# A change to a kernel

A Trainium2 kernel in Tile for eight cores. Each change is traced through the code before it is run; then its result is given, and at the end why.

## The reference

~~~python
import jax, jax.numpy as jnp
from jax import lax
import numpy as np
D_MODEL = 2048
BATCH = 1
SEQ = 256
DEPTH = 1
D_FF = 5632
FFN_RES_SCALE = 0.5
FOURIER_WIDTH = D_MODEL // 2
FOURIER_GROUPS = 4
FOURIER_GROUP_DIM = FOURIER_WIDTH // FOURIER_GROUPS
LRU_WIDTH = D_MODEL // 2
LRU_HEADS = 8
LRU_HEAD_DIM = LRU_WIDTH // LRU_HEADS
LRU_C = 8.0
N_DIRECTIONS = 2
CONV_WIDTH = 4
CONV_PAD_LEFT = 2
CONV_PAD_RIGHT = CONV_WIDTH - 1 - CONV_PAD_LEFT
N_BRANCHES = 2
IN_WIDTH = FOURIER_WIDTH + 2 * LRU_WIDTH + N_BRANCHES * D_MODEL
RMS_EPS = 1e-6
kernel_name = 'hybrid_fnet_rglru_macaron_encoder'
def rms_norm(x, g):
    xf = x.astype(jnp.float32)
    y = xf * lax.rsqrt(jnp.mean(xf * xf, axis=-1, keepdims=True) + RMS_EPS)
    return (y * g.astype(jnp.float32)).astype(x.dtype)
def swiglu(h, w_gate, w_up, w_down):
    return (jax.nn.silu(h @ w_gate) * (h @ w_up)) @ w_down
def fourier_mix(z):
    b, s, _ = z.shape
    zg = z.astype(jnp.float32).reshape(b, s, FOURIER_GROUPS, FOURIER_GROUP_DIM)
    y = jnp.fft.fft2(zg, axes=(1, 3), norm='ortho').real
    return y.reshape(b, s, FOURIER_WIDTH).astype(z.dtype)
def centred_dwconv(v, w, bias):
    s = v.shape[1]
    vp = jnp.pad(v, ((0, 0), (CONV_PAD_LEFT, CONV_PAD_RIGHT), (0, 0)))
    out = vp[:, 0:s] * w[0]
    for k in range(1, CONV_WIDTH):
        out = out + vp[:, k:k + s] * w[k]
    return out + bias
def _combine(left, right):
    a_l, b_l = left
    a_r, b_r = right
    return a_l * a_r, a_r * b_l + b_r
def linear_scan(a, u, reverse):
    _, h = lax.associative_scan(_combine, (a, u), axis=1, reverse=reverse)
    return h
def rglru_bidir(v, wa, ba, wx, bx, lam):
    b, s, _ = v.shape
    vh = v.reshape(b, s, LRU_HEADS, LRU_HEAD_DIM)
    r = jax.nn.sigmoid((jnp.einsum('bshi,dhij->dbshj', vh, wa) + ba[:, None, None]).astype(jnp.float32))
    i = jax.nn.sigmoid((jnp.einsum('bshi,dhij->dbshj', vh, wx) + bx[:, None, None]).astype(jnp.float32))
    log_a = -LRU_C * r * jax.nn.softplus(-lam.astype(jnp.float32))[:, None, None]
    a = jnp.exp(log_a)
    u = jnp.sqrt(-jnp.expm1(2.0 * log_a)) * i * vh.astype(jnp.float32)[None]
    h = linear_scan(a[0], u[0], reverse=False) + linear_scan(a[1], u[1], reverse=True)
    return h.reshape(b, s, LRU_WIDTH).astype(v.dtype)
def setup_float32(seed: int = 0) -> dict:
    key = jax.random.key(0)
    ks = jax.random.split(key, 24)
    L, D, F = DEPTH, D_MODEL, D_FF
    H, Hd = LRU_HEADS, LRU_HEAD_DIM
    def nrm(k, shape, fan_in):
        return jax.random.normal(k, shape, jnp.float32) * (fan_in ** -0.5)
    def gain(k, shape):
        return 1.0 + 0.01 * jax.random.normal(k, shape, jnp.float32)
    def bias(k, shape):
        return 0.01 * jax.random.normal(k, shape, jnp.float32)
    a_c = jax.random.uniform(ks[14], (L, N_DIRECTIONS, H, Hd), jnp.float32, 0.9, 0.999)
    s_lam = a_c ** (1.0 / LRU_C)
    lru_lambda = jnp.log(s_lam) - jnp.log1p(-s_lam)
    return {
        'x': jax.random.normal(ks[0], (BATCH, SEQ, D), jnp.float32),
        'ffn1_norm': gain(ks[1], (L, D)),
        'ffn1_w_gate': nrm(ks[2], (L, D, F), D),
        'ffn1_w_up': nrm(ks[3], (L, D, F), D),
        'ffn1_w_down': nrm(ks[4], (L, F, D), F),
        'mix_norm': gain(ks[5], (L, D)),
        'w_in': nrm(ks[6], (L, D, IN_WIDTH), D),
        'b_gates': bias(ks[7], (L, N_BRANCHES, D)),
        'conv_w': nrm(ks[8], (L, CONV_WIDTH, LRU_WIDTH), CONV_WIDTH),
        'conv_b': bias(ks[9], (L, LRU_WIDTH)),
        'lru_wa': nrm(ks[10], (L, N_DIRECTIONS, H, Hd, Hd), Hd),
        'lru_ba': bias(ks[11], (L, N_DIRECTIONS, H, Hd)),
        'lru_wx': nrm(ks[12], (L, N_DIRECTIONS, H, Hd, Hd), Hd),
        'lru_bx': bias(ks[13], (L, N_DIRECTIONS, H, Hd)),
        'lru_lambda': lru_lambda,
        'proj_a': nrm(ks[15], (L, FOURIER_WIDTH, D), FOURIER_WIDTH),
        'proj_b': nrm(ks[16], (L, LRU_WIDTH, D), LRU_WIDTH),
        'w_out': nrm(ks[17], (L, D, D), D),
        'ffn2_norm': gain(ks[18], (L, D)),
        'ffn2_w_gate': nrm(ks[19], (L, D, F), D),
        'ffn2_w_up': nrm(ks[20], (L, D, F), D),
        'ffn2_w_down': nrm(ks[21], (L, F, D), F),
        'final_norm': gain(ks[22], (D,)),
    }
def reference_float32(x, ffn1_norm, ffn1_w_gate, ffn1_w_up, ffn1_w_down, mix_norm, w_in, b_gates,
              conv_w, conv_b, lru_wa, lru_ba, lru_wx, lru_bx, lru_lambda, proj_a, proj_b, w_out,
              ffn2_norm, ffn2_w_gate, ffn2_w_up, ffn2_w_down, final_norm):
    b, s, _ = x.shape
    split_points = [FOURIER_WIDTH, FOURIER_WIDTH + LRU_WIDTH, FOURIER_WIDTH + 2 * LRU_WIDTH]
    for l in range(DEPTH):
        h = rms_norm(x, ffn1_norm[l])
        x = x + FFN_RES_SCALE * swiglu(h, ffn1_w_gate[l], ffn1_w_up[l], ffn1_w_down[l])
        u = rms_norm(x, mix_norm[l])
        z = u @ w_in[l]
        z_four, z_rec, z_gelu, z_gates = jnp.split(z, split_points, axis=-1)
        gates = jax.nn.sigmoid(z_gates.reshape(b, s, N_BRANCHES, D_MODEL) + b_gates[l])
        y_a = fourier_mix(z_four) @ proj_a[l]
        v = centred_dwconv(z_rec, conv_w[l], conv_b[l])
        y_rec = rglru_bidir(v, lru_wa[l], lru_ba[l], lru_wx[l], lru_bx[l], lru_lambda[l])
        y_b = (y_rec * jax.nn.gelu(z_gelu)) @ proj_b[l]
        merged = gates[:, :, 0, :] * y_a + gates[:, :, 1, :] * y_b
        x = x + merged @ w_out[l]
        h = rms_norm(x, ffn2_norm[l])
        x = x + FFN_RES_SCALE * swiglu(h, ffn2_w_gate[l], ffn2_w_up[l], ffn2_w_down[l])
    return rms_norm(x, final_norm)
_drawn_inputs = setup_float32
def setup_float32(seed=0):
    import zlib
    import numpy as np
    out = dict(_drawn_inputs(seed))
    spreads = {}
    factors = {'ffn1_norm': 8.0,
     'mix_norm': 23.437,
     'b_gates': 46.238,
     'lru_ba': 64.0,
     'lru_bx': 53.038,
     'ffn2_norm': 63.893,
     'final_norm': 32.016,
     'conv_b': 8.0}
    for name, (base, spread) in spreads.items():
        noise = np.random.default_rng([zlib.crc32(name.encode()), seed]).standard_normal(out[name].shape)
        drawn = base * np.exp(spread * noise) if base else spread * noise
        out[name] = __import__('jax').numpy.asarray(drawn.astype(out[name].dtype))
    for name, factor in factors.items():
        out[name] = (out[name] * factor).astype(out[name].dtype)
    return out
def setup_inputs():
    return {k: jnp.asarray(v).astype(jnp.bfloat16) for k, v in setup_float32(0).items()}
def reference(**inputs):
    out = reference_float32(**{k: v.astype(jnp.float32) for k, v in inputs.items()})
    return jax.tree.map(lambda v: v.astype(jnp.bfloat16), out)
~~~

## The kernel

This version passes the check below.

~~~python
import numpy as np
from concourse import mybir, bass
from concourse.masks import make_identity
BF = mybir.dt.bfloat16
F32 = mybir.dt.float32
AF = mybir.ActivationFunctionType
OP = mybir.AluOpType
AX = mybir.AxisListType
ET = mybir.EngineType
G8 = [list(range(8))]
D = 2048
P = 128
T = 256
F = 704
EPS = 1e-6
def input_shard_spec():
    s = ("core_a", "core_b", "hbm")
    spec = {k: (None, None, s) for k in (
        "ffn1_w_gate", "ffn1_w_up", "ffn1_w_down", "ffn2_w_gate", "ffn2_w_up", "ffn2_w_down",
        "proj_a", "proj_b", "w_out", "b_gates", "conv_w")}
    for k in ("lru_wa", "lru_wx"):
        spec[k] = (None, None, s, None, None)
    for k in ("lru_ba", "lru_bx", "lru_lambda"):
        spec[k] = (None, None, s, None)
    for k in ("mix_norm", "ffn2_norm", "conv_b"):
        spec[k] = (None, s)
    spec["final_norm"] = (s,)
    return spec
def _dft():
    n = np.arange(256)
    ang = 2.0 * np.pi * ((n[:, None] * n[None, :]) % 256) / 256.0
    c = (np.cos(ang) / 16.0).astype(np.float32)
    s = (np.sin(ang) / 16.0).astype(np.float32)
    return c, s
def kernel(tc, ins, outs):
    nc = tc.nc
    V, S, PE, PO, SP = nc.vector, nc.scalar, nc.tensor, nc.gpsimd, nc.sync
    pid = nc.partition_id()
    import ml_dtypes
    c, s = _dft()
    cs_np = np.concatenate([c, s], axis=1).astype(ml_dtypes.bfloat16)
    cg_np = np.stack([c, -s], axis=0).astype(ml_dtypes.bfloat16)
    cs_dram = nc.inline_tensor(cs_np, name="dft_seq")
    cg_dram = nc.inline_tensor(cg_np, name="dft_grp")
    from contextlib import ExitStack
    es = ExitStack()
    with es:
        pool = lambda name, **k: es.enter_context(tc.tile_pool(name=name, **k))
        es.enter_context(tc.manual_schedule(engines={ET.PE, ET.SP, ET.Pool, ET.Activation, ET.DVE}))
        cst = pool("cst", bufs=1)
        wp = pool("wp", bufs=1)
        rp = pool("rp", bufs=1)
        ps = pool("ps", bufs=6, space=bass.MemoryType.PSUM)
        pt = pool("pt", bufs=2, space=bass.MemoryType.PSUM)
        tmp = pool("tmp", bufs=2)
        ep_cm = tc.tile_pool(name="early", bufs=1)
        ep = ep_cm.__enter__()
        def mm(shape=(P, 512), dt=F32):
            return ps.tile([P, 512], F32, name="mm", tag="mm")
        xn = ep.tile([P, 2, D], BF, name="xn")
        junkt = wp.tile([P, 2, D], BF, name="junk", tag="wi")
        junk, junk2 = junkt[:, 0, :], junkt[:, 1, :]
        xv = ins["x"][0].rearrange("(t p) c -> p t c", p=P)
        for q in range(4):
            SP.dma_start(out=xn[:, :, q * 512:(q + 1) * 512], in_=xv[:, :, q * 512:(q + 1) * 512])
        g1row = cst.tile([16, P], BF, name="g1row")
        S.dma_start(out=g1row[:], in_=ins["ffn1_norm"].rearrange("o (k p) -> (o k) p", p=P))
        warm = ep.tile([P, 512], BF, name="warm")
        V.memset(warm[:], 0.0)
        idf = cst.tile([P, P], F32, name="idf")
        make_identity(nc, idf[:])
        idb = cst.tile([P, P], BF, name="idb")
        V.tensor_copy(idb[:], idf[:])
        onf = cst.tile([P, P], F32, name="onf")
        V.memset(onf[:], 1.0)
        onb = cst.tile([P, 1], BF, name="onb")
        V.memset(onb[:], 1.0)
        mhalf = cst.tile([P, 2], F32, name="mhalf")
        V.memset(mhalf[:], -0.5)
        m3 = [mm() for _ in range(3)]
        for _ in range(8):
            PE.matmul(m3[0][:], lhsT=warm[:, 0:128], rhs=warm[:], start=True, stop=True)
        wq, small = [], []
        depth = [4]
        def wdma(out, in_):
            b = SP.dma_start(out=out, in_=in_)
            if len(wq) >= depth[0]:
                tc.add_manual_dep(b.ins, wq[-depth[0]].ins.name,
                                  mybir.DependencyInfo(mybir.DependencyClass.Sync, mybir.DependencyReason.DATA),
                                  reason="bounded queue")
            wq.append(b)
            if len(wq) >= 25:
                for _ in range(2 if len(small) > 6 else 1 if len(wq) > 38 and small else 0):
                    small.pop(0)()
        prow = cst.tile([32, P], BF, name="prow")
        V.memset(prow[:], 0.0)
        rows = {}
        nrow = 0
        def prm(name, ap, n):
            nonlocal nrow
            small.append(lambda o=prow[nrow:nrow + n, :], i=ap: SP.dma_start(out=o, in_=i))
            rows[name] = nrow
            nrow += n
        prm("gm", ins["mix_norm"].rearrange("o (k p) -> (o k) p", p=P), 2)
        prm("g2", ins["ffn2_norm"].rearrange("o (k p) -> (o k) p", p=P), 2)
        prm("bg", ins["b_gates"][0].rearrange("b (k p) -> b k p", p=P), 4)
        prm("cw", ins["conv_w"][0], 4)
        prm("cb", ins["conv_b"][:, :], 1)
        prm("ba", ins["lru_ba"][0, :, 0, :], 2)
        prm("bx", ins["lru_bx"][0, :, 0, :], 2)
        prm("lam", ins["lru_lambda"][0, :, 0, :], 2)
        xr = ep.tile([P, 2, 256], BF, name="xr")
        small.append(lambda: SP.dma_start(out=xr[:], in_=xv[:, :, bass.ds(pid * 256, 256)]))
        lw = cst.tile([P, 4, P], BF, name="lw")
        small.append(lambda: SP.dma_start(out=lw[:, 0:2, :], in_=ins["lru_wa"][0, :, 0].rearrange("d i j -> i d j")))
        small.append(lambda: SP.dma_start(out=lw[:, 2:4, :], in_=ins["lru_wx"][0, :, 0].rearrange("d i j -> i d j")))
        cs = cst.tile([P, 2, 512], BF, name="cs")
        small.append(lambda: SP.dma_start(out=cs[:], in_=cs_dram[:, :].rearrange("(t p) f -> p t f", p=P)))
        cg = cst.tile([P, 2, 2, P], BF, name="cg")
        for z in range(2):
            small.append(lambda z=z: SP.dma_start(out=cg[:, z], in_=cg_dram[z].rearrange("(t p) f -> p t f", p=P)[:, :, bass.ds((pid % 2) * 128, 128)]))
        gF = cst.tile([P, 256], BF, name="gF")
        small.append(lambda: SP.dma_start(out=gF[:], in_=ins["final_norm"][:].unsqueeze(0).to_broadcast([P, 256])))
        win = ins["w_in"][0].rearrange("(k p) f -> p k f", p=P)
        def wv(name):
            return ins[name][0].rearrange("(k p) f -> p k f", p=P)
        def load_gu(pre):
            g, u = wv(pre + "_w_gate"), wv(pre + "_w_up")
            g1 = wp.tile([P, 16, 2, 384], BF, name="gu_a", tag="gu_a")
            g2 = wp.tile([P, 16, 704], BF, name="gu_b", tag="gu_b")
            n = 2 if pre == "ffn1" else 4
            for k in range(0, 16, n):
                wdma(out=g1[:, k:k + n, 0, :], in_=g[:, k:k + n, 0:384])
                wdma(out=g1[:, k:k + n, 1, :], in_=u[:, k:k + n, 0:384])
            for k in range(0, 16, 4):
                wdma(out=g2[:, k:k + 4, 0:320], in_=g[:, k:k + 4, 384:704])
                wdma(out=g2[:, k:k + 4, 384:704], in_=u[:, k:k + 4, 384:704])
            return g1, g2
        def tail_copy(g2):
            for k in (0, 8):
                PO.tensor_copy(g2[:, k:k + 8, 320:384], g2[:, k:k + 8, 640:704])
        dt_tail = cst.tile([P, 8, 256], BF, name="dt_tail")
        def load_down(pre, tag):
            w = ins[pre + "_w_down"][0].rearrange("(r f) c -> f r c", f=F)
            d = wp.tile([P, 5, 8, 256], BF, name="dwn", tag=tag)
            for j in (0, 1, 2, 3):
                for h in (0, 4):
                    wdma(out=d[:, j, h:h + 4, :], in_=w[j * 128:j * 128 + 128, h:h + 4, :])
            wdma(out=dt_tail[0:64, :, :], in_=w[640:704, :, :])
            for j in (4,):
                for h in (0, 4):
                    wdma(out=d[:, j, h:h + 4, :], in_=w[j * 128:j * 128 + 128, h:h + 4, :])
            return d
        gu1 = load_gu("ffn1")
        dn1 = load_down("ffn1", "dn")
        H1 = [rp.tile([P, 8, 256], BF, name=f"h1_{j}", tag=f"h{j}") for j in range(6)]
        X1 = [rp.tile([P, 8, 2, 128], BF, name=f"x1_{h}", tag=f"xg{h}") for h in range(2)]
        Q1 = [rp.tile([P, 8], F32, name=f"q1_{h}", tag=f"q{h}") for h in range(2)]
        Q2 = [rp.tile([P, 8], F32, name=f"q2_{h}") for h in range(2)]
        Q3 = [rp.tile([P, 8], F32, name=f"q3_{h}") for h in range(2)]
        YF = rp.tile([P, 8, 256], BF, name="yf", tag="y0")
        YB = rp.tile([P, 8, 256], BF, name="yb", tag="y1")
        MG = [rp.tile([P, 8, 2, 128], BF, name=f"mg{h}", tag=f"mg{h}") for h in range(2)]
        pg = pt.tile([P, 512], F32, name="tr", tag="tr")
        pgb = pg[:].bitcast(BF)
        PE.transpose(pgb[:, 0:16], g1row[:, :], idb[0:16, 0:16])
        g1T = cst.tile([P, 16], F32, name="g1T")
        V.tensor_copy(g1T[:], pgb[:, 0:16])
        xT = ep.tile([P, 16, T], BF, name="xT")
        def x_pair(k2):
            if k2 % 5 < 2:
                t_ = pt.tile([P, 512], F32, name="tr", tag="tr")
            else:
                t_ = mm()
            tb = t_[:].bitcast(BF)
            for kk in range(2):
                for t in range(2):
                    k = 2 * k2 + kk
                    PE.transpose(tb[:, kk * 256 + t * 128:kk * 256 + t * 128 + 128], xn[:, t, k * 128:(k + 1) * 128], idb[:])
            V.tensor_scalar_mul(xT[:, 2 * k2, :], tb[:, 0:256], g1T[:, 2 * k2:2 * k2 + 1])
            S.activation(xT[:, 2 * k2 + 1, :], tb[:, 256:512], AF.Copy, scale=g1T[:, 2 * k2 + 1:2 * k2 + 2])
        def gu3(ks):
            for k in ks:
                for m in range(3):
                    for w in range(2):
                        PE.matmul(m3[m][:, w * 256:w * 256 + 256], lhsT=gu1[0][:, k, w, m * 128:(m + 1) * 128], rhs=xT[:, k, :],
                                  start=(k == 0 and w == 0), stop=(k == 15 and w == 1))
        for k2 in range(4):
            x_pair(k2)
        gu3(range(0, 4))
        x_pair(4)
        x_pair(5)
        gu3(range(4, 8))
        x_pair(6)
        x_pair(7)
        q0 = cst.tile([P, 2], F32, name="q0")
        S.activation(junk, xn[:, 0, :], AF.Square, accum_out=q0[:, 0:1])
        V.scalar_tensor_tensor(junk2, xn[:, 1, :], 1.0, xn[:, 1, :], OP.mult, OP.mult, accum_out=q0[:, 1:2])
        wi = wp.tile([P, 16, 1024], BF, name="wi", tag="wi")
        OZR, OZF, OZG, OGT = 0, 128, 384, 512
        for k in (0, 8):
            wdma(out=wi[:, k:k + 8, OZR:OZR + 128], in_=win[:, k:k + 8, bass.ds(pid * 128 + 1024, 128)])
        for k in range(0, 16, 4):
            wdma(out=wi[:, k:k + 4, OZF:OZF + 256], in_=win[:, k:k + 4, bass.ds((pid // 2) * 256, 256)])
        for k in (0, 8):
            wdma(out=wi[:, k:k + 8, OZG:OZG + 128], in_=win[:, k:k + 8, bass.ds(pid * 128 + 2048, 128)])
        for b in range(2):
            for k in range(0, 16, 4):
                wdma(out=wi[:, k:k + 4, OGT + b * 256:OGT + b * 256 + 256],
                             in_=win[:, k:k + 4, bass.ds(pid * 256 + 3072 + b * 2048, 256)])
        def rstd_of(q, n):
            v = tmp.tile([P, 2], F32, name="rv", tag="rv")
            V.tensor_scalar(v[:, 0:n], q, 1.0 / D, EPS, OP.mult, OP.add)
            r = cst.tile([P, 2], F32, name=f"rs{len(rs_list)}", tag=f"rs{len(rs_list)}")
            PO.tensor_tensor(r[:, 0:n], v[:, 0:n], mhalf[:, 0:n], OP.pow)
            rs_list.append(r)
            return r
        rs_list = []
        def bcast_rows(r, cols, R, offs):
            t_ = pt.tile([P, 512], F32, name="tr", tag="tr")
            for i, (cc_, o) in enumerate(zip(cols, offs)):
                dg = tmp.tile([P, P], F32, name="dg", tag="dg")
                V.tensor_scalar_mul(dg[:], idf[:], r[:, cc_:cc_ + 1])
                PE.matmul(t_[:, i * 128:i * 128 + 128], lhsT=onf[:], rhs=dg[:], start=(i == 0), stop=(i == len(cols) - 1))
            V.tensor_copy(R[:, offs[0]:offs[0] + 128 * len(cols)], t_[:, 0:128 * len(cols)])
        r0 = rstd_of(q0[:, 0:2], 2)
        R1 = cst.tile([P, T], F32, name="R1")
        def gu_evac(pst, R, n, dst):
            b = tmp.tile([P, 2, 256], F32, name="gus", tag="gus")
            V.tensor_tensor(b[:, :, 0:n], pst, R.unsqueeze(1).to_broadcast([P, 2, n]), OP.mult)
            sg = tmp.tile([P, 256], F32, name="sg", tag="sg")
            S.activation(sg[:, 0:n], b[:, 0, 0:n], AF.Silu)
            V.tensor_tensor(dst, sg[:, 0:n], b[:, 1, 0:n], OP.mult)
        def tail_evac(pst, R, n, dst):
            b = tmp.tile([P, 2, 256], F32, name="gus", tag="gus")
            V.tensor_tensor(b[0:64, 0, 0:n], pst[0:64], R[0:64], OP.mult)
            V.tensor_tensor(b[0:64, 1, 0:n], pst[64:128], R[64:128], OP.mult)
            sg = tmp.tile([P, 256], F32, name="sg", tag="sg")
            S.activation(sg[0:64, 0:n], b[0:64, 0, 0:n], AF.Silu)
            V.tensor_tensor(dst[0:64], sg[0:64, 0:n], b[0:64, 1, 0:n], OP.mult)
        V.memset(dt_tail[64:128], 0.0)
        hl = cst.tile([P, 6, T], BF, name="hl", tag="hl")
        V.memset(hl[64:128, 5, :], 0.0)
        cc_cm = tc.collective(replica_groups=G8, shared_outs=[t[:] for t in H1 + X1 + Q1 + Q2 + Q3 + [YF, YB] + MG], sems=34)
        cc = cc_cm.__enter__()
        semi = [0]
        def ag(dst, src, pat="R p f -> S p R f"):
            sem = cc.sems[semi[0]]
            semi[0] += 1
            inc = cc.remote_dma_broadcast_einops(dst, src, remote_sem=sem, repeat=pat)
            cc.wait_inc(sem, inc, acquire=[dst])
        gu3(range(8, 14))
        bcast_rows(r0, (0, 1), R1, (0, 128))
        gu3(range(14, 16))
        for m in range(3):
            gu_evac(m3[m][:].rearrange("p (w t) -> p w t", w=2), R1[:], T, hl[:, m, :])
            ag(H1[m][:], hl[:, m, :])
        tail_copy(gu1[1])
        def gu1_tile(m):
            pm_ = mm()
            for k in range(16):
                for w in range(2):
                    PE.matmul(pm_[:, w * 256:w * 256 + 256], lhsT=gu1[1][:, k, w * 384 + (m - 3) * 128:w * 384 + (m - 2) * 128], rhs=xT[:, k, :],
                              start=(k == 0 and w == 0), stop=(k == 15 and w == 1))
            gu_evac(pm_[:].rearrange("p (w t) -> p w t", w=2), R1[:], T, hl[:, m, :])
            ag(H1[m][:], hl[:, m, :])
        gu1_tile(3)
        tl = mm()
        for k in range(16):
            PE.matmul(tl[:, 0:256], lhsT=gu1[1][:, k, 256:384], rhs=xT[:, k, :], start=(k == 0), stop=(k == 15))
        tail_evac(tl[:, 0:256], R1[:], T, hl[:, 5, :])
        ag(H1[5][:], hl[:, 5, :])
        gu1_tile(4)
        def dweight(d, j, r, lo, n):
            if j < 5:
                return d[:, j, r, lo:lo + n]
            return dt_tail[:, r, lo:lo + n]
        JO = (0, 1, 2, 3, 5, 4)
        x1 = cst.tile([P, 2, T], F32, name="x1")
        x2 = cst.tile([P, 2, T], F32, name="x2")
        x1g = cst.tile([P, 2, T], F32, name="x1g")
        def finish_shard(acc, half, res, resg, xnew, g05):
            hs = slice(half * 128, half * 128 + 128)
            a3 = acc[:, 0:256].rearrange("p (d t) -> p d t", d=2)
            xg = tmp.tile([P, 2, 128], BF, name="xg", tag="xg")
            for d in range(2):
                V.scalar_tensor_tensor(xg[:, d, :], a3[:, d], g05[:, d:d + 1], resg[:, d, hs], OP.mult, OP.add)
            V.scalar_tensor_tensor(xnew[:, :, hs], a3, 0.5, res[:, :, hs], OP.mult, OP.add)
            sq = tmp.tile([P, 2, 128], BF, name="sq", tag="sq")
            S.activation(sq[:], xnew[:, :, hs], AF.Square)
            return xg, sq
        def ssq_mm(sq):
            t_ = pt.tile([P, 512], F32, name="tr", tag="tr")
            for dt in range(2):
                PE.matmul(t_[:, 0:1], lhsT=sq[:, dt, :], rhs=onb[:], start=(dt == 0), stop=(dt == 1))
            qs = tmp.tile([P, 1], F32, name="qs", tag="qs")
            V.tensor_copy(qs[:], t_[:, 0:1])
            return qs
        def q_to_rstd(q):
            v = tmp.tile([P, 1], F32, name="qv", tag="qv")
            V.reduce_sum(v[:], q[:], axis=AX.X)
            return rstd_of(v[:], 1)
        def down_t(d, H, half, mid=None):
            acc = mm()
            n = 0
            for j in JO:
                for r in range(8):
                    for dt in range(2):
                        PE.matmul(acc[:, dt * 128:dt * 128 + 128], lhsT=dweight(d, j, r, dt * 128, 128),
                                  rhs=H[j][:, r, half * 128:half * 128 + 128],
                                  start=(n == 0), stop=(n == 95))
                        n += 1
                        if mid and n == mid[0]:
                            mid[1]()
            return acc
        def par(name, i=0, n=1):
            return pm[:, rows[name] + i:rows[name] + i + n]
        pm = cst.tile([P, 32], F32, name="pm")
        hb = cst.tile([P, 12], F32, name="hb")
        xresg = cst.tile([P, 2, T], F32, name="xresg")
        sp4 = cst.tile([P, 4], F32, name="sp4")
        xres = cst.tile([P, 2, T], F32, name="xres", tag="xres")
        def small_transposes():
            pps = pt.tile([P, 512], F32, name="tr", tag="tr")
            ppsb = pps[:].bitcast(BF)
            PE.transpose(ppsb[:, 0:32], prow[:, :], idb[0:32, 0:32])
            V.tensor_copy(pm[:], ppsb[:, 0:32])
            V.tensor_scalar_mul(hb[:, 0:4], par("bg", 0, 4), 0.5)
            V.tensor_scalar_mul(hb[:, 4:6], par("ba", 0, 2), 0.5)
            V.tensor_scalar_mul(hb[:, 6:8], par("bx", 0, 2), 0.5)
            V.tensor_scalar_mul(hb[:, 8:10], par("gm", 0, 2), 0.5)
            V.tensor_scalar_mul(hb[:, 10:12], par("g2", 0, 2), 0.5)
            S.activation(sp4[:, 2:4], par("lam", 0, 2), AF.Softplus, scale=-1.0)
            V.tensor_scalar_mul(sp4[:, 0:2], sp4[:, 2:4], -4.0)
            V.tensor_scalar_mul(sp4[:, 2:4], sp4[:, 2:4], 4.0)
            t_ = pt.tile([P, 512], F32, name="tr", tag="tr")
            tb = t_[:].bitcast(BF)
            for dt in range(2):
                for t in range(2):
                    PE.transpose(tb[:, dt * 256 + t * 128:dt * 256 + t * 128 + 128], xr[:, t, dt * 128:(dt + 1) * 128], idb[:])
            S.activation(xres[:].rearrange("p a b -> p (a b)"), tb[:, 0:512], AF.Copy)
            for d in range(2):
                V.tensor_scalar_mul(xresg[:, d, :], tb[:, d * 256:d * 256 + 256], par("gm", d))
        acc = down_t(dn1, H1, 0, (64, small_transposes))
        xgA, sqA = finish_shard(acc, 0, xres, xresg, x1, hb[:, 8:10])
        ag(X1[0][:], xgA[:], "R p d t -> S p R d t")
        st = {}
        def midA():
            qs = ssq_mm(sqA)
            ag(Q1[0][:], qs[:], "R p f -> S p (R f)")
        acc = down_t(dn1, H1, 1, (32, midA))
        xgB, sqB = finish_shard(acc, 1, xres, xresg, x1, hb[:, 8:10])
        ag(X1[1][:], xgB[:], "R p d t -> S p R d t")
        rA = q_to_rstd(Q1[0])
        RM = cst.tile([P, T], F32, name="RM")
        ep_cm.__exit__(None, None, None)
        lp = pool("late", bufs=1)
        def acts(h, k):
            return X1[h][:, k // 2, k % 2, :]
        pj = wp.tile([P, 32, 256], BF, name="pj", tag="dn")
        for k in (0, 4):
            wdma(out=pj[:, k:k + 4, :], in_=wv("proj_a")[:, k:k + 4, :])
        for k in (0, 4):
            wdma(out=pj[:, 8 + k:12 + k, :], in_=wv("proj_b")[:, k:k + 4, :])
        for k in range(0, 16, 4):
            wdma(out=pj[:, 16 + k:20 + k, :], in_=wv("w_out")[:, k:k + 4, :])
        depth[0] = 3
        gu2 = load_gu("ffn2")
        zr = lp.tile([P, T + 3], F32, name="zr")
        V.memset(zr[:, 0:2], 0.0)
        V.memset(zr[:, T + 2:T + 3], 0.0)
        zf = lp.tile([P, 2, 256], BF, name="zf")
        zg = lp.tile([P, T], F32, name="zg")
        tg = lp.tile([P, 4, T], BF, name="tg")
        rsm = {}
        def proj_w(acc, sl, off, h, n=128):
            for k in range(16):
                PE.matmul(acc[:, sl:sl + n], lhsT=wi[:, k, off:off + n], rhs=acts(h, k), start=(k == 0), stop=(k == 15))
        def z_rec(h):
            a = mm()
            proj_w(a, 0, OZR, h)
            return a
        def z_rec_ev(a, h):
            V.tensor_tensor(zr[:, 2 + h * 128:130 + h * 128], a[:, 0:128], RM[:, h * 128:h * 128 + 128], OP.mult)
        def z_four(h, r):
            a = mm()
            for k in range(16):
                PE.matmul(a[:, 0:256], lhsT=acts(h, k), rhs=wi[:, k, OZF:OZF + 256], start=(k == 0), stop=(k == 15))
            S.activation(zf[:, h, :], a[:, 0:256], AF.Copy, scale=r[:, 0:1])
        def z_gelu(h):
            a = mm()
            proj_w(a, 0, OZG, h)
            V.tensor_tensor(zg[:, h * 128:h * 128 + 128], a[:, 0:128], RM[:, h * 128:h * 128 + 128], OP.mult)
        def gates_mm(a, h, gs):
            for g in gs:
                for k in range(16):
                    PE.matmul(a[:, g * 128:g * 128 + 128], lhsT=wi[:, k, OGT + g * 128:OGT + g * 128 + 128], rhs=acts(h, k),
                              start=(k == 0 and g == 0), stop=(k == 15 and g == 3))
        def gates_ev(a, h):
            hs = slice(h * 128, h * 128 + 128)
            b = tmp.tile([P, 4, 128], F32, name="gb", tag="gus")
            V.tensor_tensor(b[:], a[:].rearrange("p (g t) -> p g t", g=4), RM[:, hs].unsqueeze(1).to_broadcast([P, 4, 128]), OP.mult)
            for g in range(4):
                S.activation(tg[:, g, hs], b[:, g, :], AF.Tanh, scale=0.5, bias=hb[:, g:g + 1])
        a0 = z_rec(0)
        qs = ssq_mm(sqB)
        ag(Q1[1][:], qs[:], "R p f -> S p (R f)")
        z_four(0, rA)
        bcast_rows(rA, (0,), RM, (0,))
        z_rec_ev(a0, 0)
        for d in range(2):
            S.activation(x1g[:, d, :], x1[:, d, :], AF.Copy, scale=par("g2", d))
        dum = cst.tile([P, 2], F32, name="dum")
        S.activation(dum[:], mhalf[:], AF.Exp)
        z_gelu(0)
        a1 = z_rec(1)
        rB = q_to_rstd(Q1[1])
        z_four(1, rB)
        bcast_rows(rB, (0,), RM, (128,))
        z_rec_ev(a1, 1)
        g0 = mm()
        va = lp.tile([P, T], F32, name="va")
        V.tensor_scalar(va[:], zr[:, 0:T], par("cw", 0), par("cb"), OP.mult, OP.add)
        vb = lp.tile([P, T], F32, name="vb")
        V.scalar_tensor_tensor(vb[:], zr[:, 1:T + 1], par("cw", 1), va[:], OP.mult, OP.add)
        V.scalar_tensor_tensor(va[:], zr[:, 2:T + 2], par("cw", 2), vb[:], OP.mult, OP.add)
        V.scalar_tensor_tensor(vb[:], zr[:, 3:T + 3], par("cw", 3), va[:], OP.mult, OP.add)
        v16 = lp.tile([P, T], BF, name="v16")
        V.tensor_copy(v16[:], vb[:])
        z_gelu(1)
        gates_mm(g0, 0, (0, 1))
        gq = va
        V.tensor_tensor(gq[:], zg[:], zg[:], OP.mult)
        V.tensor_scalar(gq[:], gq[:], 0.044715, 1.0, OP.mult, OP.add)
        V.tensor_tensor(gq[:], gq[:], zg[:], OP.mult)
        gr, gi = mm(), mm()
        for d in range(2):
            PE.matmul(gr[:, d * 256:d * 256 + 256], lhsT=lw[:, d, :], rhs=v16[:], start=(d == 0), stop=(d == 1))
        for d in range(2):
            PE.matmul(gi[:, d * 256:d * 256 + 256], lhsT=lw[:, 2 + d, :], rhs=v16[:], start=(d == 0), stop=(d == 1))
        tr_ = lp.tile([P, 2, T], F32, name="tr_")
        ti_ = lp.tile([P, 2, T], F32, name="ti_")
        th = lp.tile([P, 2, T], F32, name="th")
        al = lp.tile([P, 2, T], F32, name="al")
        h0 = lp.tile([P, T], F32, name="h0")
        h1 = lp.tile([P, T], F32, name="h1")
        gt2 = zr[:, 0:T]
        for d in range(2):
            S.activation(tr_[:, d, :], gr[:, d * 256:d * 256 + 256], AF.Tanh, scale=0.5, bias=hb[:, 4 + d:5 + d])
        for d in range(2):
            S.activation(al[:, d, :], tr_[:, d, :], AF.Exp, scale=sp4[:, d:d + 1], bias=sp4[:, d:d + 1])
            S.activation(th[:, d, :], tr_[:, d, :], AF.Tanh, scale=sp4[:, 2 + d:3 + d], bias=sp4[:, 2 + d:3 + d])
        for d in range(2):
            S.activation(ti_[:, d, :], gi[:, d * 256:d * 256 + 256], AF.Tanh, scale=0.5, bias=hb[:, 6 + d:7 + d])
        S.activation(gt2, gq[:], AF.Tanh, scale=0.7978845608028654)
        for d in range(2):
            V.tensor_tensor(tr_[:, d, :], al[:, d, :], al[:, d, :], OP.mult)
            V.scalar_tensor_tensor(tr_[:, d, :], tr_[:, d, :], 1.0, th[:, d, :], OP.add, OP.mult)
        for d in range(2):
            S.activation(th[:, d, :], tr_[:, d, :], AF.Sqrt)
        AB = lp.tile([P, 2, 512], BF, name="AB")
        for jt in range(2):
            a = mm()
            for t in range(2):
                PE.matmul(a[:], lhsT=zf[:, t, jt * 128:jt * 128 + 128], rhs=cs[:, t, :], start=(t == 0), stop=(t == 1))
            S.activation(AB[:, jt, :], a[:], AF.Copy)
        for d in range(2):
            V.scalar_tensor_tensor(ti_[:, d, :], ti_[:, d, :], 1.0, vb[:], OP.add, OP.mult)
        V.scalar_tensor_tensor(gt2, gt2, 1.0, zg[:], OP.add, OP.mult)
        for d in range(2):
            V.scalar_tensor_tensor(ti_[:, d, :], ti_[:, d, :], 0.5, th[:, d, :], OP.mult, OP.mult)
            if d == 0:
                V.tensor_tensor_scan(h0[:], al[:, 0, :], ti_[:, 0, :], 0.0, OP.mult, OP.add)
            else:
                V.tensor_tensor_scan(h1[:, ::-1], al[:, 1, ::-1], ti_[:, 1, ::-1], 0.0, OP.mult, OP.add)
        V.tensor_tensor(h0[:], h0[:], h1[:], OP.add)
        ybl = lp.tile([P, T], BF, name="ybl")
        V.scalar_tensor_tensor(ybl[:], gt2, 0.5, h0[:], OP.mult, OP.mult)
        gates_mm(g0, 0, (2, 3))
        g1 = mm()
        gates_mm(g1, 1, (0, 1))
        yfl = lp.tile([P, T], BF, name="yfl")
        a = mm()
        n = 0
        for z in range(2):
            for jt in range(2):
                PE.matmul(a[:, 0:256], lhsT=cg[:, z, jt, :], rhs=AB[:, jt, z * 256:z * 256 + 256], start=(n == 0), stop=(n == 3))
                n += 1
        S.activation(yfl[:], a[:, 0:256], AF.Copy)
        ag(YF[:], yfl[:])
        ag(YB[:], ybl[:])
        gates_mm(g1, 1, (2, 3))
        gates_ev(g0, 0)
        gates_ev(g1, 1)
        depth[0] = 2
        dn2 = load_down("ffn2", "wi")
        def keep_warm(n):
            t_ = pt.tile([P, 512], F32, name="tr", tag="tr")
            for _ in range(n):
                PE.matmul(t_[:, 0:256], lhsT=idb[:], rhs=cs[:, 0, 0:256], start=True, stop=True)
        pj_ps = [[mm(), mm()], [mm(), mm()]]
        mrg = [tmp.tile([P, 2, 2, 128], F32, name="mrg", tag="gus") for _ in range(2)]
        def proj_br(h, br):
            hs = slice(h * 128, h * 128 + 128)
            a = pj_ps[h][br]
            src, base = ((YF, 0), (YB, 8))[br]
            for ct in range(2):
                for rr in range(8):
                    PE.matmul(a[:, ct * 128:ct * 128 + 128], lhsT=pj[:, base + rr, ct * 128:ct * 128 + 128],
                              rhs=src[:, rr, hs], start=(ct == 0 and rr == 0), stop=(ct == 1 and rr == 7))
            V.scalar_tensor_tensor(mrg[h][:, br], tg[:, 2 * br:2 * br + 2, hs], 1.0, a[:, 0:256].rearrange("p (g t) -> p g t", g=2), OP.add, OP.mult)
        def merge(h):
            ml = tmp.tile([P, 2, 128], BF, name="ml", tag="ml")
            V.tensor_tensor(ml[:], mrg[h][:, 0], mrg[h][:, 1], OP.add)
            ag(MG[h][:], ml[:], "R p d t -> S p R d t")
        def outp(h):
            a = mm()
            n = 0
            for k in range(16):
                for dt in range(2):
                    PE.matmul(a[:, dt * 128:dt * 128 + 128], lhsT=pj[:, 16 + k, dt * 128:dt * 128 + 128],
                              rhs=MG[h][:, k // 2, k % 2, :], start=(n == 0), stop=(n == 31))
                    n += 1
            return a
        proj_br(0, 0)
        proj_br(1, 0)
        proj_br(0, 1)
        merge(0)
        proj_br(1, 1)
        merge(1)
        keep_warm(16)
        H2 = [[H1[j][:].rearrange("p r t -> p (r t)")[:, h * 1024:h * 1024 + 1024].rearrange("p (r t) -> p r t", r=8) for j in range(6)] for h in range(2)]
        X2 = X1
        X3 = [YF, YB]
        acc = outp(0)
        xgA, sqA = finish_shard(acc, 0, x1, x1g, x2, hb[:, 10:12])
        ag(X2[0][:], xgA[:], "R p d t -> S p R d t")
        acc = outp(1)
        qs = ssq_mm(sqA)
        ag(Q2[0][:], qs[:], "R p f -> S p (R f)")
        xgB, sqB = finish_shard(acc, 1, x1, x1g, x2, hb[:, 10:12])
        ag(X2[1][:], xgB[:], "R p d t -> S p R d t")
        rA = q_to_rstd(Q2[0])
        RF = cst.tile([P, T], F32, name="RF")
        x2n = cst.tile([P, 2, 256], F32, name="x2n", tag="xres")
        hl2 = cst.tile([P, 2, 6, 128], BF, name="hl2", tag="hl")
        V.memset(hl2[64:128, :, 5, :], 0.0)
        def gu2_tile(h, m):
            pm_ = mm()
            for k in range(16):
                for w in range(2):
                    lt = gu2[0][:, k, w, m * 128:(m + 1) * 128] if m < 3 else gu2[1][:, k, w * 384 + (m - 3) * 128:w * 384 + (m - 2) * 128]
                    PE.matmul(pm_[:, w * 128:w * 128 + 128], lhsT=lt, rhs=X2[h][:, k // 2, k % 2, :],
                              start=(k == 0 and w == 0), stop=(k == 15 and w == 1))
            return pm_
        def gu2_ev(pm_, h, m):
            hs = slice(h * 128, h * 128 + 128)
            gu_evac(pm_[:, 0:256].rearrange("p (w t) -> p w t", w=2), RF[:, hs], 128, hl2[:, h, m, :])
            ag(H2[h][m], hl2[:, h, m, :])
        def gu2_tail(h):
            hs = slice(h * 128, h * 128 + 128)
            t_ = mm()
            for k in range(16):
                PE.matmul(t_[:, 0:128], lhsT=gu2[1][:, k, 256:384], rhs=X2[h][:, k // 2, k % 2, :], start=(k == 0), stop=(k == 15))
            tail_evac(t_[:, 0:128], RF[:, hs], 128, hl2[:, h, 5, :])
            ag(H2[h][5], hl2[:, h, 5, :])
        keep_warm(14)
        qs = ssq_mm(sqB)
        ag(Q2[1][:], qs[:], "R p f -> S p (R f)")
        p0 = gu2_tile(0, 0)
        p1 = gu2_tile(0, 1)
        p2 = gu2_tile(0, 2)
        bcast_rows(rA, (0,), RF, (0,))
        gu2_ev(p0, 0, 0)
        rB = q_to_rstd(Q2[1])
        gu2_ev(p1, 0, 1)
        gu2_ev(p2, 0, 2)
        tail_copy(gu2[1])
        gu2_ev(gu2_tile(0, 3), 0, 3)
        bcast_rows(rB, (0,), RF, (128,))
        gu2_tail(0)
        gu2_ev(gu2_tile(0, 4), 0, 4)
        for m in (0, 1, 2, 3):
            gu2_ev(gu2_tile(1, m), 1, m)
        for t in range(2):
            t_ = pt.tile([P, 512], F32, name="tr", tag="tr")
            for dt in range(2):
                PE.transpose(t_[:, dt * 128:dt * 128 + 128], x2[:, dt, t * 128:t * 128 + 128], idf[:])
            V.tensor_copy(x2n[:, t, :], t_[:, 0:256])
        gu2_tail(1)
        gu2_ev(gu2_tile(1, 4), 1, 4)
        def down_n(h):
            a = mm()
            n = 0
            for j in JO:
                for r in range(8):
                    PE.matmul(a[:, 0:256], lhsT=H2[h][j][:, r, :], rhs=dweight(dn2, j, r, 0, 256), start=(n == 0), stop=(n == 47))
                    n += 1
            return a
        ot = wp.tile([P, 2, 8, 256], BF, name="ot", tag="dn")
        for h in range(2):
            a = down_n(h)
            x3 = tmp.tile([P, 256], F32, name="x3", tag="x3")
            V.scalar_tensor_tensor(x3[:], a[:, 0:256], 0.5, x2n[:, h, :], OP.mult, OP.add)
            x3g = tmp.tile([P, 256], BF, name="x3g", tag="x3g")
            V.tensor_tensor(x3g[:], x3[:], gF[:], OP.mult)
            jk = tmp.tile([P, 256], BF, name="jk", tag="jk")
            qs = tmp.tile([P, 1], F32, name="qs3", tag="qs")
            S.activation(jk[:], x3[:], AF.Square, accum_out=qs[:])
            ag(Q3[h][:], qs[:], "R p f -> S p (R f)")
            ag(X3[h][:], x3g[:])
            r = q_to_rstd(Q3[h])
            o = ot[:, h]
            ov = outs[0][0, h * 128:h * 128 + 128, :].rearrange("p (a b) -> p a b", a=8)
            V.tensor_scalar_mul(o[:, 0:4, :], X3[h][:, 0:4, :], r[:, 0:1])
            SP.dma_start(out=ov[:, 0:4], in_=o[:, 0:4])
            V.tensor_scalar_mul(o[:, 4:8, :], X3[h][:, 4:8, :], r[:, 0:1])
            S.dma_start(out=ov[:, 4:8], in_=o[:, 4:8])
        cc_cm.__exit__(None, None, None)
~~~

## The check

Each version is built for the chip and then run in the instruction-level simulator with its race detector on. The run must end, and the outputs must be finite and agree with the reference within bounds. A version can fail by a data race, a semaphore race, a deadlock, NaN or inf, wrong values, a read of memory that it has not written, or a refusal by the build. The simulator fills memory that was never written with NaN and refuses most reads of bytes that still belong to an earlier tile. Tile gives a tile its slot at its first write; tiles of one tag take their slots in the order in which the code first writes them, while other ready work may be reordered; a deadlock over slots is found when the kernel is built. The race detector takes semaphore waits and drains, with what follows from them, as order. Queue order serves between TensorE's matmuls and transposes, except in the row-tile case below; on another engine it does not order a compute instruction's write after an earlier compute instruction's read, whatever the distance. It also counts as data races, when nothing orders them, two engines on one PSUM bank and 32-partition quadrant, reads included; two matmuls from different row tiles of one tiling mode into one bank and quadrant; and two Pool instructions in which different Q7 cores both read or both write the same 16 partitions, the cores being counted from each operand's start partition. A wait on an engine's compute instruction covers its earlier compute instructions. Most reads of SBUF or PSUM bytes last written under another tensor's name are refused, padding included.

## Change 1, to the kernel above

~~~diff
--- before.py
+++ after.py
@@ -82,15 +82,27 @@
             PE.matmul(m3[0][:], lhsT=warm[:, 0:128], rhs=warm[:], start=True, stop=True)
         wq, small = [], []
         depth = [4]
+        pend, gate = [], [None]
         def wdma(out, in_):
+            pend.append((out, in_))
+        def go(n=99, after=None):
+            gate[0] = after
+            for _ in range(min(n, len(pend))):
+                issue(*pend.pop(0))
+        def issue(out, in_):
             b = SP.dma_start(out=out, in_=in_)
             if len(wq) >= depth[0]:
                 tc.add_manual_dep(b.ins, wq[-depth[0]].ins.name,
                                   mybir.DependencyInfo(mybir.DependencyClass.Sync, mybir.DependencyReason.DATA),
                                   reason="bounded queue")
+            if gate[0] is not None:
+                tc.add_manual_dep(b.ins, gate[0].ins.name,
+                                  mybir.DependencyInfo(mybir.DependencyClass.Sync, mybir.DependencyReason.DATA),
+                                  reason="let the broadcast go first")
+                gate[0] = None
             wq.append(b)
             if len(wq) >= 25:
-                for _ in range(2 if len(small) > 6 else 1 if len(wq) > 38 and small else 0):
+                for _ in range(2 if len(small) > 7 else 1 if len(wq) > 50 and small else 0):
                     small.pop(0)()
         prow = cst.tile([32, P], BF, name="prow")
         V.memset(prow[:], 0.0)
@@ -153,6 +165,7 @@
             return d
         gu1 = load_gu("ffn1")
         dn1 = load_down("ffn1", "dn")
+        go()
         H1 = [rp.tile([P, 8, 256], BF, name=f"h1_{j}", tag=f"h{j}") for j in range(6)]
         X1 = [rp.tile([P, 8, 2, 128], BF, name=f"x1_{h}", tag=f"xg{h}") for h in range(2)]
         Q1 = [rp.tile([P, 8], F32, name=f"q1_{h}", tag=f"q{h}") for h in range(2)]
@@ -208,6 +221,7 @@
             for k in range(0, 16, 4):
                 wdma(out=wi[:, k:k + 4, OGT + b * 256:OGT + b * 256 + 256],
                              in_=win[:, k:k + 4, bass.ds(pid * 256 + 3072 + b * 2048, 256)])
+        go(7)
         def rstd_of(q, n):
             v = tmp.tile([P, 2], F32, name="rv", tag="rv")
             V.tensor_scalar(v[:, 0:n], q, 1.0 / D, EPS, OP.mult, OP.add)
@@ -284,11 +298,11 @@
             a3 = acc[:, 0:256].rearrange("p (d t) -> p d t", d=2)
             xg = tmp.tile([P, 2, 128], BF, name="xg", tag="xg")
             for d in range(2):
-                V.scalar_tensor_tensor(xg[:, d, :], a3[:, d], g05[:, d:d + 1], resg[:, d, hs], OP.mult, OP.add)
+                last = V.scalar_tensor_tensor(xg[:, d, :], a3[:, d], g05[:, d:d + 1], resg[:, d, hs], OP.mult, OP.add)
             V.scalar_tensor_tensor(xnew[:, :, hs], a3, 0.5, res[:, :, hs], OP.mult, OP.add)
             sq = tmp.tile([P, 2, 128], BF, name="sq", tag="sq")
             S.activation(sq[:], xnew[:, :, hs], AF.Square)
-            return xg, sq
+            return xg, sq, last
         def ssq_mm(sq):
             t_ = pt.tile([P, 512], F32, name="tr", tag="tr")
             for dt in range(2):
@@ -342,15 +356,16 @@
             for d in range(2):
                 V.tensor_scalar_mul(xresg[:, d, :], tb[:, d * 256:d * 256 + 256], par("gm", d))
         acc = down_t(dn1, H1, 0, (64, small_transposes))
-        xgA, sqA = finish_shard(acc, 0, xres, xresg, x1, hb[:, 8:10])
+        xgA, sqA, eA = finish_shard(acc, 0, xres, xresg, x1, hb[:, 8:10])
         ag(X1[0][:], xgA[:], "R p d t -> S p R d t")
         st = {}
         def midA():
             qs = ssq_mm(sqA)
             ag(Q1[0][:], qs[:], "R p f -> S p (R f)")
         acc = down_t(dn1, H1, 1, (32, midA))
-        xgB, sqB = finish_shard(acc, 1, xres, xresg, x1, hb[:, 8:10])
+        xgB, sqB, eB = finish_shard(acc, 1, xres, xresg, x1, hb[:, 8:10])
         ag(X1[1][:], xgB[:], "R p d t -> S p R d t")
+        go(after=eB)
         rA = q_to_rstd(Q1[0])
         RM = cst.tile([P, T], F32, name="RM")
         ep_cm.__exit__(None, None, None)
@@ -364,8 +379,9 @@
             wdma(out=pj[:, 8 + k:12 + k, :], in_=wv("proj_b")[:, k:k + 4, :])
         for k in range(0, 16, 4):
             wdma(out=pj[:, 16 + k:20 + k, :], in_=wv("w_out")[:, k:k + 4, :])
-        depth[0] = 3
+        go()
         gu2 = load_gu("ffn2")
+        go(2)
         zr = lp.tile([P, T + 3], F32, name="zr")
         V.memset(zr[:, 0:2], 0.0)
         V.memset(zr[:, T + 2:T + 3], 0.0)
@@ -412,7 +428,6 @@
             S.activation(x1g[:, d, :], x1[:, d, :], AF.Copy, scale=par("g2", d))
         dum = cst.tile([P, 2], F32, name="dum")
         S.activation(dum[:], mhalf[:], AF.Exp)
-        z_gelu(0)
         a1 = z_rec(1)
         rB = q_to_rstd(Q1[1])
         z_four(1, rB)
@@ -427,6 +442,7 @@
         V.scalar_tensor_tensor(vb[:], zr[:, 3:T + 3], par("cw", 3), va[:], OP.mult, OP.add)
         v16 = lp.tile([P, T], BF, name="v16")
         V.tensor_copy(v16[:], vb[:])
+        z_gelu(0)
         z_gelu(1)
         gates_mm(g0, 0, (0, 1))
         gq = va
@@ -475,7 +491,7 @@
                 V.tensor_tensor_scan(h1[:, ::-1], al[:, 1, ::-1], ti_[:, 1, ::-1], 0.0, OP.mult, OP.add)
         V.tensor_tensor(h0[:], h0[:], h1[:], OP.add)
         ybl = lp.tile([P, T], BF, name="ybl")
-        V.scalar_tensor_tensor(ybl[:], gt2, 0.5, h0[:], OP.mult, OP.mult)
+        eY = V.scalar_tensor_tensor(ybl[:], gt2, 0.5, h0[:], OP.mult, OP.mult)
         gates_mm(g0, 0, (2, 3))
         g1 = mm()
         gates_mm(g1, 1, (0, 1))
@@ -489,11 +505,11 @@
         S.activation(yfl[:], a[:, 0:256], AF.Copy)
         ag(YF[:], yfl[:])
         ag(YB[:], ybl[:])
+        depth[0] = 3
+        go(4, after=eY)
         gates_mm(g1, 1, (2, 3))
         gates_ev(g0, 0)
         gates_ev(g1, 1)
-        depth[0] = 2
-        dn2 = load_down("ffn2", "wi")
         def keep_warm(n):
             t_ = pt.tile([P, 512], F32, name="tr", tag="tr")
             for _ in range(n):
@@ -511,8 +527,9 @@
             V.scalar_tensor_tensor(mrg[h][:, br], tg[:, 2 * br:2 * br + 2, hs], 1.0, a[:, 0:256].rearrange("p (g t) -> p g t", g=2), OP.add, OP.mult)
         def merge(h):
             ml = tmp.tile([P, 2, 128], BF, name="ml", tag="ml")
-            V.tensor_tensor(ml[:], mrg[h][:, 0], mrg[h][:, 1], OP.add)
+            e = V.tensor_tensor(ml[:], mrg[h][:, 0], mrg[h][:, 1], OP.add)
             ag(MG[h][:], ml[:], "R p d t -> S p R d t")
+            return e
         def outp(h):
             a = mm()
             n = 0
@@ -527,18 +544,21 @@
         proj_br(0, 1)
         merge(0)
         proj_br(1, 1)
-        merge(1)
+        go(3, after=merge(1))
         keep_warm(16)
         H2 = [[H1[j][:].rearrange("p r t -> p (r t)")[:, h * 1024:h * 1024 + 1024].rearrange("p (r t) -> p r t", r=8) for j in range(6)] for h in range(2)]
         X2 = X1
         X3 = [YF, YB]
         acc = outp(0)
-        xgA, sqA = finish_shard(acc, 0, x1, x1g, x2, hb[:, 10:12])
+        xgA, sqA, eA = finish_shard(acc, 0, x1, x1g, x2, hb[:, 10:12])
         ag(X2[0][:], xgA[:], "R p d t -> S p R d t")
+        go(after=eA)
+        dn2 = load_down("ffn2", "wi")
+        go()
         acc = outp(1)
         qs = ssq_mm(sqA)
         ag(Q2[0][:], qs[:], "R p f -> S p (R f)")
-        xgB, sqB = finish_shard(acc, 1, x1, x1g, x2, hb[:, 10:12])
+        xgB, sqB, eB = finish_shard(acc, 1, x1, x1g, x2, hb[:, 10:12])
         ag(X2[1][:], xgB[:], "R p d t -> S p R d t")
         rA = q_to_rstd(Q2[0])
         RF = cst.tile([P, T], F32, name="RF")
@@ -568,16 +588,15 @@
         qs = ssq_mm(sqB)
         ag(Q2[1][:], qs[:], "R p f -> S p (R f)")
         p0 = gu2_tile(0, 0)
-        p1 = gu2_tile(0, 1)
-        p2 = gu2_tile(0, 2)
         bcast_rows(rA, (0,), RF, (0,))
         gu2_ev(p0, 0, 0)
         rB = q_to_rstd(Q2[1])
-        gu2_ev(p1, 0, 1)
+        gu2_ev(gu2_tile(0, 1), 0, 1)
+        p2 = gu2_tile(0, 2)
+        bcast_rows(rB, (0,), RF, (128,))
         gu2_ev(p2, 0, 2)
         tail_copy(gu2[1])
         gu2_ev(gu2_tile(0, 3), 0, 3)
-        bcast_rows(rB, (0,), RF, (128,))
         gu2_tail(0)
         gu2_ev(gu2_tile(0, 4), 0, 4)
         for m in (0, 1, 2, 3):
~~~

### Trace

1. The hunks in order.
   - Hunk 1: `wdma` only appends to `pend`. `go` pops and `issue` emits the DMA, with the `wq` depth edge and an optional gate edge. The `small` thresholds move from 6 to 7 and from 38 to 50.
   - Hunk 2: `go()` after the ffn1 and down loads (tags gu_a, gu_b, dn, and `dt_tail`).
   - Hunk 3: `go(7)` after the `wi` list.
   - Hunk 4: `finish_shard` also returns its last `xg` instruction.
   - Hunk 5: callers unpack three values; `go(after=eB)` follows the second shard.
   - Hunk 6: `go()` after pj, `depth[0] = 3` removed, `go(2)` after gu2.
   - Hunks 7 and 8: `z_gelu(0)` moves after `v16` (PSUM tag mm, `zg`).
   - Hunks 9 and 10: `eY` is kept, `go(4, after=eY)` is added with depth 3, and dn2 is removed there.
   - Hunks 11 and 12: `merge` returns its add, `go(3, after=merge(1))`; then `go(after=eA)`, dn2 loaded, `go()`.
   - Hunk 13: p1 and p2 are formed later, and the second `bcast_rows` into RF moves earlier.

2. Counts of weight DMAs. ffn1 `load_gu` has n = 2, so 8 trips of 2 give 16, and the g2 loop gives 4 x 2 = 8, in all 24. `load_down` gives 8 + 1 + 2 = 11. The first `go()` issues 35. The `wi` list is 2 + 4 + 2 + 8 = 16; `go(7)` brings `wq` to 42 and leaves 9 pending. `go(after=eB)` brings it to 51. pj adds 2 + 2 + 4 = 8, giving 59.

3. ffn2 uses n = 4: 4 x 2 + 8 = 16 DMAs. `go(2)`, `go(4)`, `go(3)` issue 9 and `go(after=eA)` the other 7. Does any gu2 read come before these? The first is `gu2_tile(0, 0)`, after the last of them in the code. Closed. dn2's 11 go out in the following `go()`, before `down_n`. Closed.

4. Is every `small` entry still issued in time? The list is built before the first `go()`: prm gm, g2, bg, cw, cb, ba, bx, lam (8), then xr, two lw, cs, two cg, gF. That is 15 entries.
   The pop count is fixed once per issue by `range(2 if len(small) > 7 else 1 if len(wq) > 50 and small else 0)`.
   - wq 25: 15 becomes 13.
   - wq 26: 13 becomes 11.
   - wq 27: 11 becomes 9.
   - wq 28: 9 becomes 7.
   - wq 29: 7 > 7 is false and 29 > 50 is false, so nothing pops. The same holds through wq 35 and through 36 to 42.
   
   So eight entries, exactly the eight prm rows, go out. The head of `small` is then the xr load.

5. How did the old constants serve xr? With `> 6`, wq 29 saw 7 entries and popped two: xr and the first lw. The remaining five went at wq 39 to 43, inside the wi list. The one-step change of the threshold therefore falls just on the xr entry; the parity of 15 makes 7 a stopping point.

6. When is xr read? `small_transposes` has `PE.transpose(tb[...], xr[:, t, dt * 128:(dt + 1) * 128], idb[:])`. It is passed as `mid` to `down_t(dn1, H1, 0, (64, small_transposes))` and called at n == 64 of 96, hmm-free by count: the loop makes 6 x 8 x 2 = 96 matmuls. That point stands before the first `finish_shard`, the second `down_t`, and `go(after=eB)`.
   Between `go(7)` and `go(after=eB)` no `go` or `issue` occurs, so `wq` is 42 there. Does any other line write xr? The only writer is the lambda `SP.dma_start(out=xr[:], in_=xv[:, :, bass.ds(pid * 256, 256)])`. Its turn comes at wq 51, the last of the nine DMAs of `go(after=eB)`. The transposes thus read `xr` before any write of it in the code.

7. Could scheduling repair it? All five engines are listed in `tc.manual_schedule(...)`, and dependencies follow the order in which the code traces accesses. A later write is at best a write-after-read of xr, so the DMA is held behind the transposes. Also that issue list carries a gate on `eB`, which needs `xresg`, which is made from those very transposes. The read cannot see the load. xr has its own tag in `early` with one slot, so its bytes belong to no earlier xr tile and were never written under that name. The values would flow into `xres`, `xresg`, `xgA`; the first event is the read itself.

8. The other small entries: lw goes at wq 52 and 53, cs at 54, cg at 55 and 56, gF at 57, all within pj's `go()`. First reads are lw in the `gr` matmul, cs in the AB loop, cg in `yfl`, and gF at the very end. All come later in the code. The prm rows are issued before `prow` is transposed. Closed.

9. The wi tail: the nine pending DMAs are the second `OZG` half and all eight gate DMAs, since 2 + 4 + 1 = 7 went out. `z_rec` and `z_four` read `OZR` and `OZF`; `z_gelu` reads `OZG` after `go(after=eB)`. Closed by that line.

10. Can the gates deadlock? `eB`, `eY`, `merge(1)` and `eA` are VectorE instructions that precede the gated DMAs in the code, and none needs the gated weights. pj takes dn1's slot after dn1's last matmul is traced; dn2 takes wi's slot after `gates_mm(g1, 1, (2, 3))`. No cycle is visible.

11. `z_gelu(0)` moved: `zg` columns 0 to 127 are written before `gq` reads `zg`, and RM's first half is complete. For PSUM, the Trainium skill's page on PSUM gives eight banks; the pools hold 6 + 2, unchanged. `g0` is first written after both gelu tiles, and those are evacuated at once. Closed.

12. RF order: `bcast_rows(rB, (0,), RF, (128,))` follows `rB` and precedes every `gu2_ev(..., 1, m)`. It writes columns 128 to 255 while h = 0 reads 0 to 127. Closed. Step 6's stray wording changes nothing: the call sits at n == 64.

13. Weighing: one certain fault on every schedule, the read of `xr` by the transposes in `small_transposes` with its load still in `small`. No earlier race or deadlock was found. A build that objects to a read of a tile without a slot would report the same unwritten read. The forecast is a failure by a read of memory never written.

Verdict before the run: it reads memory that it has not written, or goes out of bounds (chance of passing: 4 in 100).

### Result

The version produced NaN or inf.

~~~text
concourse.bass_interp.WorkerFailure: Worker process crashed during simulation: 2 (exit code 1), 3 (exit code 1), 7 (exit code 1)
Worker 2 raised bass_rust.NonfiniteError: tr_629 has 65536 nan elements, 100%
(The other workers' errors are in this exception's `raised`, and on stderr.)
~~~

## Trying a fix

Steps 4 to 7 found this: `tr_629` is likely the tile of `small_transposes`, whose copy reads `tb[:, 0:512]`, 128 x 512 = 65536 elements, all from unwritten `xr`. The repair must pop `xr` before `down_t`; restoring the first threshold does so and keeps the later one.

~~~diff
--- before.py
+++ after.py
@@ -103,5 +103,5 @@
             wq.append(b)
             if len(wq) >= 25:
-                for _ in range(2 if len(small) > 7 else 1 if len(wq) > 50 and small else 0):
+                for _ in range(2 if len(small) > 6 else 1 if len(wq) > 50 and small else 0):
                     small.pop(0)()
         prow = cst.tile([32, P], BF, name="prow")
~~~

At `wq` 29 seven entries are left, so `xr` and the first `lw` load go out inside the first `go()`, before the transposes. The other five follow at `wq` 51 to 55, ahead of the `gr` matmul, the `AB` loop, `yfl` and `gF`. No space changes. The gates and the moved gelu, which the NaN may have kept from being exercised fully, remain the risk; no cycle or race shows in them, so a pass is likely. Chance of passing: 90 in 100.

The patched version passed the check.

The pass bears out the cause, though which instruction read `tr_629` stays the try's own likely reading. The patch cures the fault: `xr` and the first `lw` load go out at DMA 29, and nothing is silenced. It gives up only the first threshold's move. Keeping `len(wq) > 38` instead would also pop `xr`, at DMA 39 in `go(7)`; that was not tried. The patched version was not run on a chip.

## Why change 1 failed

The deciding rule comes from the code: a load traced after its reader cannot supply it, and the simulator's NaN fill exposes this. Before the change two tests protected the transposes. `len(small) > 6` popped `xr` at DMA 29, and had it not, `len(wq) > 38` would have done so within the `wi` list, still ahead of `down_t`.

A chip would be harmed too (not run). The transposes would read whatever SBUF held, and the residual `x1` and its gained copy `xg` would be wrong.

The trace in hindsight. The forecast of a failure was right, and so was its cause; the kind it named, a read of unwritten memory, is not the kind reported, which is NaN. Steps 4 to 6 decided it, and their recounts hold.

Step 7 is false in "the first event is the read itself": the transposes read the fill without refusal, and the reported event is NaN in a `tr` tile. Step 13 repeats this in "a failure by a read of memory never written". Step 5 is incomplete where it lays the loss of `xr` on the one-step change alone: the move from 38 to 50 was needed too, and so was `go(7)`. Had the whole `wi` list gone out there, `wq` would have reached 51 before `down_t` and popped `xr`.

The result settles that the build accepts the late load. The patched version differs only in the first threshold, so the gates, the moved `z_gelu(0)` and the reordered `RF` rows of steps 10 to 12 pass in the simulator. Neither the trace nor the runs showed a second fault.

To carry over. When a change alters the thresholds or the issue points of a side queue drained by a counter, replay the counter by hand to the first reader of each queued load. Here `len(small) > 7` left seven loads queued and `len(wq) > 50`, with `go(7)` stopping `wq` at 42, held them past `small_transposes`; of the seven, only `xr` had a reader that early.
